# A change to a kernel

A Trainium2 kernel in raw Bass. Each change is traced through the code before it is run; then its result is given, and at the end why.

## The inputs

From the reference program:

~~~python
D_MODEL = 2048
BATCH = 1
SEQ = 256
DEPTH = 1
DEC_BATCH = 8
DEC_SEQ = 4
PAST_LEN = 2048
PAGE_SIZE = 128
HEAD_DIM = 128
NSA_WIDTH = D_MODEL // 2
NSA_HEADS = NSA_WIDTH // HEAD_DIM
NSA_KV_HEADS = 2
HPG = NSA_HEADS // NSA_KV_HEADS
KV_WIDTH = NSA_KV_HEADS * HEAD_DIM
CMP_BLOCK = 32
CMP_STRIDE = 16
SEL_BLOCK = 64
N_SELECT = 16
WINDOW = 512
FORCE_BONUS = 1e4
SEL_QBLOCK = 32
WIN_QBLOCK = 128
RWKV_WIDTH = D_MODEL - NSA_WIDTH
RWKV_HEAD_DIM = 64
RWKV_HEADS = RWKV_WIDTH // RWKV_HEAD_DIM
DECAY_LORA = 64
ICLR_LORA = 64
GATE_LORA = 128
GN_EPS = 64e-5
MIX_WIDTH = NSA_WIDTH + RWKV_WIDTH
N_GROUPS = 4
EXPERTS_PER_GROUP = 8
N_EXPERTS = N_GROUPS * EXPERTS_PER_GROUP
EXPERT_TOP_K = 2
D_EXPERT = 512
MOE_BLOCK = 64
NORM_EPS = 1e-6
NEG_INF = -1e30
Q_OFF = 0
CMP_OFF = Q_OFF + NSA_WIDTH
SLC_OFF = CMP_OFF + 2 * KV_WIDTH
WIN_OFF = SLC_OFF + 2 * KV_WIDTH
RKV_OFF = WIN_OFF + 2 * KV_WIDTH
GATE_OFF = RKV_OFF + 3 * RWKV_WIDTH
IN_WIDTH = GATE_OFF + 3 * NSA_HEADS
~~~

The reference program's inputs, by name, type and shape:

~~~text
x_prompt: float32 [1, 256, 2048]
x_sample: float32 [8, 4, 2048]
c_prompt: float32 [1, 2048]
c_sample: float32 [8, 2048]
cache_cmp_kv: float32 [1, 160, 128, 2, 2, 128]
cache_slc_kv: float32 [1, 160, 128, 2, 2, 128]
page_table: int32 [8, 16]
state_win_kv: float32 [1, 8, 512, 2, 2, 128]
state_wkv: float32 [1, 8, 16, 64, 64]
state_shift: float32 [1, 8, 2048]
w_ada: float32 [1, 2048, 12288]
b_ada: float32 [1, 12288]
norm1: float32 [1, 2048]
w_in: float32 [1, 2048, 5656]
cmp_k_w1: float32 [1, 32, 128, 128]
cmp_k_pe: float32 [1, 32, 128]
cmp_k_w2: float32 [1, 128, 128]
cmp_v_w1: float32 [1, 32, 128, 128]
cmp_v_pe: float32 [1, 32, 128]
cmp_v_w2: float32 [1, 128, 128]
mu_rkv: float32 [1, 3072]
mu_wag: float32 [1, 3, 2048]
decay_w0: float32 [1, 1024]
decay_w1: float32 [1, 2048, 64]
decay_w2: float32 [1, 64, 1024]
iclr_a0: float32 [1, 1024]
iclr_a1: float32 [1, 2048, 64]
iclr_a2: float32 [1, 64, 1024]
gate_g1: float32 [1, 2048, 128]
gate_g2: float32 [1, 128, 1024]
k_k: float32 [1, 1024]
k_a: float32 [1, 1024]
r_k: float32 [1, 16, 64]
ln_x_w: float32 [1, 1024]
ln_x_b: float32 [1, 1024]
w_out: float32 [1, 2048, 2048]
norm2: float32 [1, 2048]
w_router_group: float32 [1, 2048, 4]
b_router_group: float32 [1, 4]
w_router_expert: float32 [1, 2048, 32]
b_router_expert: float32 [1, 32]
w_gate: float32 [1, 32, 2048, 512]
w_up: float32 [1, 32, 2048, 512]
w_down: float32 [1, 32, 512, 2048]
norm_f: float32 [2048]
~~~

## The kernel

This version passes the check below. Parts that the changes do not touch are left out, as marked.

~~~python
from contextlib import ExitStack
import concourse.bass as bass
from concourse import mybir
F32 = mybir.dt.float32
I32 = mybir.dt.int32
ALU = mybir.AluOpType
ACT = mybir.ActivationFunctionType
AX = mybir.AxisListType
P = 128
D = 2048
KT = D // P
TP = 256
NB = 8
TS = 4
NS = NB * TS
NT = TP + NS
# ... lines 17 to 23 left out
RT = 8
NC = 1 + NB
# ... lines 26 to 28 left out
(C_NORM1, C_NORM2, C_MUWAG, C_MURKV, C_W0, C_A0, C_KK, C_KA, C_RK, C_LNW, C_LNB, C_NORMF, C_BADA) = (
    0, 16, 32, 80, 104, 112, 120, 128, 136, 144, 152, 160, 176)
# ... lines 31 to 35 left out
        self.sem, self.last = sem, None
# ... lines 37 to 40 left out
    def __init__(self, eng, sem, base=0):
        self.eng, self.sem, self.base, self.n = eng, sem, base, 0
# ... lines 43 to 49 left out
        self.base = self.start + i * per
    def leave(self, count):
        assert self.n == self.per, self.n
        self.base, self.n = self.start + count * self.per, 0
    def settle(self):
        self.base, self.n = self.base + self.n, 0
# ... lines 56 to 58 left out
    k.sb = lambda name, shape, dt=F32, c=ctx: c.enter_context(nc.sbuf_tensor("sb_" + name, shape, dt))
    k.right = lambda name, shape, dt, c: c.enter_context(nc.sbuf_tensor("sb_" + name, shape, dt, side="right"))
    k.sem = lambda name: ctx.enter_context(nc.semaphore(name))
    k.bank = [ctx.enter_context(nc.psum_tensor(f"bank{i}", [P, 512], F32)) for i in range(8)]
    k.steps = Steps(k.sem("dve_step"))
    k.s_norm, k.norms = [k.sem("norm_" + n) for n in ("squared", "summed", "rooted")], 0
    k.ident = k.sb("ident", [P, P])
    k.ones = k.sb("ones", [P, P])
    k.stack = k.sb("stack", [P, 32])
    k.headones = k.sb("headones", [P, P])
    k.par = k.sb("par", [P, N_PAR])
    k.eps = k.sb("eps", [P, 4])
    k.mod = k.sb("mod", [P, 96, NC])
    k.xT = k.sb("xT", [P, KT, NT])
    k.mixT = k.sb("mixT", [P, KT, NT])
    k.peb = k.sb("pe_bias", [P, 2])
    return k
def phase_start(k, A):
# ... lines 77 to 79 left out
    RING = 3
    PER = 6 * D // CH // NB
    PG = 4
    with ExitStack() as c:
        sb = lambda name, shape, dt=F32: k.sb(name, shape, dt, c)
        k.spent = []
        def sem(name):
            k.spent.append(c.enter_context(nc.semaphore(name)))
            return k.spent[-1]
# ... lines 89 to 104 left out
        s_c = sem("a_c_rows")
        s_w = [sem(f"a_w_landed{i}") for i in range(RING)]
# ... lines 107 to 121 left out
        with nc.Block() as block:
# ... lines 123 to 199 left out
            def _(pool):
# ... lines 201 to 209 left out
                pool.affine_select(out=k.ident[:, :], in_=k.ident[:, :], compare_op=ALU.not_equal, fill=1.0,
                                   base=0, pattern=[[-1, P]], channel_multiplier=1).then_inc(s_const, 1)
                pool.affine_select(out=k.headones[:, 0:64], in_=k.headones[:, 0:64], compare_op=ALU.is_ge, fill=0.0,
                                   base=63, pattern=[[0, 64]], channel_multiplier=-1).then_inc(s_const, 1)
                pool.affine_select(out=k.headones[:, 64:128], in_=k.headones[:, 64:128], compare_op=ALU.is_ge,
                                   fill=0.0, base=-64, pattern=[[0, 64]], channel_multiplier=1).then_inc(s_const, 1)
# ... lines 216 to 340 left out
        ins = pe.matmul(k.bank[7][0:n, g * P:(g + 1) * P], sil[:, 1, g * n:(g + 1) * n], w2[:, 1, :],
                        start=True, stop=True)
    ins.then_inc(s_out, 1)
def phase_norm1(k, A):
    nc = k.nc
    with ExitStack() as c:
        sb = lambda name, shape, dt=F32: k.sb(name, shape, dt, c)
# ... lines 348 to 351 left out
        s_c = k.sem("b_tile_copied")
        with nc.Block() as block:
            @block.sync
            def _(sp):
                sp.dma_start(rows[0][:, :], A["x_prompt"][0, 0:128, :]).then_inc(s_x[0], 16)
                sp.dma_start(rows[1][:, :], A["x_prompt"][0, 128:256, :]).then_inc(s_x[1], 16)
                sp.dma_start(rows[2][:, :], A["x_sample"].rearrange("b t d -> (b t) d")).then_inc(s_x[2], 16)
                sp.dma_start(rows[3][:, :], A["state_shift"][0]).then_inc(s_x[3], 16)
                for r in range(2):
                    sp.dma_start(k.w_in[r][:, :, :], A["w_in"][0].rearrange("(k p) n -> p k n", p=P)
                                 [:, :, r * 512:(r + 1) * 512]).then_inc(k.s_w_in[r], 16)
            @block.gpsimd
            def _(pool):
                for spent in k.spent:
                    pool.sem_clear(spent)
            @block.tensor
            def _(pe):
                for i in range(4):
                    pe.wait_ge(s_x[i], 16)
                for t in range(KT):
                    if t >= 4:
                        pe.wait_ge(s_c, 2 * (t - 3))
                    for i, (at, n) in enumerate(ROWS + ((NT, NB),)):
                        ins = pe.transpose(k.bank[t % 4][:, at:at + n], rows[i][0:n, t * P:(t + 1) * P],
                                           k.ident[0:n, 0:n])
                    ins.then_inc(s_t, 1)
            @block.scalar
            def _(act):
                for t in range(KT):
                    act.wait_ge(s_t, t + 1)
                    act.copy(k.xT[:, t, :], k.bank[t % 4][:, 0:NT]).then_inc(s_c, 1)
                    act.copy(k.hT[:, t, NT:NX], k.bank[t % 4][:, NT:NX]).then_inc(s_c, 1)
    norm_block(k, "b1", k.xT, k.hT, C_NORM1, 0, 16)
    with ExitStack() as c:
        last = k.sb("last_cols", [P, KT, NC], F32, c)
        last_rows = k.sb("last_rows", [NC, D], F32, c)
        s_l, s_t, s_r, s_o = k.sem("b_last_cols"), k.sem("b_last_transposed"), k.sem("b_last_rows"), k.sem("b_last_out")
        with nc.Block() as block:
            @block.vector
            def _(dve):
                dve.tensor_copy(last[:, :, 0:1], k.hT[:, :, TP - 1:TP]).then_inc(s_l, 1)
                dve.tensor_copy(last[:, :, 1:NC], k.hT[:, :, TP + TS - 1:NT:TS]).then_inc(s_l, 1)
                for q in range(4):
                    dve.wait_ge(s_t, q + 1)
                    dve.tensor_copy(last_rows[:, q * 512:(q + 1) * 512], k.bank[q][0:NC, :]).then_inc(s_r, 1)
            @block.tensor
            def _(pe):
                pe.wait_ge(s_l, 2)
                for t in range(KT):
                    ins = pe.transpose(k.bank[t // 4][0:NC, (t % 4) * P:(t % 4 + 1) * P], last[:, t, :], k.ident[:, :])
                    if t % 4 == 3:
                        ins.then_inc(s_t, 1)
            @block.sync
            def _(sp):
                sp.wait_ge(s_r, 4)
                sp.dma_start(A["shift_prompt"][0], last_rows[0:1, :]).then_inc(s_o, 16)
                sp.dma_start(A["shift_sample"][0], last_rows[1:NC, :]).then_inc(s_o, 16)
                sp.wait_ge(s_o, 32)
def norm_block(k, pfx, src, dst, gain_col, shift, scale):
    nc = k.nc
    with ExitStack() as c:
        sb = lambda name, shape: k.sb(pfx + name, shape, F32, c)
        tmp, rstd, sd, g = sb("tmp", [P, KT, NT]), sb("rstd", [P, NT]), sb("sd", [P, NT]), sb("gain", [P, KT, NC])
        s_q, s_s, s_sd = k.s_norm
        before = k.norms
# ... lines 417 to 438 left out
            def _(pe):
                for t in range(KT):
                    pe.wait_ge(s_q, before * KT + t + 1)
                    ins = pe.matmul(k.bank[0][:, 0:NT], k.ones[:, :], tmp[:, t, :], start=(t == 0), stop=(t == KT - 1))
                ins.then_inc(s_s, 1)
            @block.scalar
            def _(act):
                act.wait_ge(s_s, before + 1)
                act.activation(sd[:, :], k.bank[0][:, 0:NT], ACT.Sqrt, bias=k.eps[:, 0:1], scale=1.0 / D)\
                   .then_inc(s_sd, 1)
def phase_in(k, A):
    nc = k.nc
    CH, N_CH, RING = 512, IN_TILES * P // 512, 2
    NG = 24
    with ExitStack() as c:
        sb = lambda name, shape, dt=F32: k.sb(name, shape, dt, c)
        w = k.w_in
        wg = sb("w_in_gate", [P, KT, NG])
        s_w = k.s_w_in
# ... lines 458 to 460 left out
        s_g = k.sem("c_gates_multiplied")
# ... lines 462 to 464 left out
        with nc.Block() as block:
            @block.sync
            def _(sp):
                def load(r, n, used):
                    sp.wait_ge(s_tile, used)
                    sp.dma_start(w[r][:, :, :], w_view[:, :, bass.ds(n * CH, CH)]).then_inc(s_w[r], 16)
                sp.dma_start(wg[:, :, :], w_view[:, :, GATE_OFF:IN_W]).then_inc(s_wg, 16)
                with sp.Fori(1, FULL) as it:
                    for r in range(RING):
                        load(r, it * RING + r, (it * RING + r - RING + 1) * 4)
                load(0, FULL * RING, (FULL * RING - RING + 1) * 4)
            @block.tensor
            def _(pe):
                def chunk(r, n, landed, first=False):
                    pe.wait_ge(s_w[r], landed)
# ... lines 480 to 493 left out
                for i, (at, n) in enumerate(ROWS):
# ... lines 495 to 497 left out
                    ins.then_inc(s_g, 1)
# ... lines 499 to 510 left out
            def _(act):
                copies(act, act.copy, 0)
                for i, (at, n) in enumerate(ROWS):
                    act.wait_ge(s_g, i + 1)
                    act.activation(k.gates[0:n, i, :], k.bank[4 + i][0:n, 0:NG], ACT.Sigmoid).then_inc(s_gc, 1)
            @block.vector
            def _(dve):
                copies(dve, lambda out, in_: dve.tensor_scalar(out, in_, 1.0, None, ALU.mult), 1)
HT = 16
# ... lines 520 to 529 left out
def phase_lora(k, A):
    nc = k.nc
    with ExitStack() as c:
        sb = lambda name, shape, dt=F32: k.sb(name, shape, dt, c)
# ... lines 534 to 539 left out
        s_w, s_v, s_x = k.sem("f_lora_weights"), k.sem("f_lora_dve"), k.sem("f_mixed_input")
        s_used, s_act, s_hi, s_out = k.sem("f_tile_used"), k.sem("f_low_activated"), k.sem("f_high"), k.sem("f_high_done")
        dst = [k.dec, k.a, k.g]
        with nc.Block() as block:
            @block.sync
            def _(sp):
                for w, src in ((w1, (A["decay_w1"], A["iclr_a1"], A["gate_g1"])),):
                    for tile, s in zip(w, src):
                        sp.dma_start(tile[:, :, :], s[0].rearrange("(k p) n -> p k n", p=P)).then_inc(s_w, 16)
                for tile, s in zip(w2, (A["decay_w2"], A["iclr_a2"], A["gate_g2"])):
                    sp.dma_start(tile[:, :], s[0]).then_inc(s_w, 16)
            @block.vector
            def _(dve):
                step = Chain(dve, s_v)
                shift_differences(dve, step, dx, k.hT, slice(0, KT))
                for i in range(3):
                    for t in range(KT):
                        m = i * KT + t
                        if m >= XR:
                            dve.wait_ge(s_used, m - XR + 1)
                        mu = k.par[:, C_MUWAG + i * KT + t:C_MUWAG + i * KT + t + 1]
                        dve.scalar_tensor_tensor(out=xm[:, m % XR, :], in0=dx[:, t, :], scalar=mu, in1=k.hT[:, t, 0:NT],
                                                 op0=ALU.mult, op1=ALU.add).then_inc(s_x, 1)
            @block.tensor
            def _(pe):
                pe.wait_ge(s_w, 16 * 6)
# ... lines 566 to 581 left out
            def _(act):
# ... lines 583 to 586 left out
                for m in range(3 * RT):
# ... lines 588 to 592 left out
                    else:
                        col = (C_W0, C_A0)[i] + t
                        act.activation(dst[i][:, t, :], ps, ACT.Sigmoid, bias=k.par[:, col:col + 1]).then_inc(s_out, 1)
                act.wait_ge(s_out, 3 * RT)
                act.activation(k.dec[:, :, :], k.dec[:, :, :], ACT.Exp, scale=-0.6065306597126334).then_inc(s_out, 1)
def scan_buffers(k, c):
    sb = lambda name, shape, dt=F32: k.right(name, shape, dt, c)
# ... lines 600 to 611 left out
def scan_masks(k, pool):
    n = [0]
    def select(m, in_, op, base, pattern, cm):
        pool.affine_select(out=m, in_=in_, compare_op=op, fill=0.0, base=base, pattern=pattern,
                           channel_multiplier=cm).then_inc(k.s_masks, 1)
# ... lines 617 to 634 left out
def phase_rkv(k, A):
    nc = k.nc
    r, kx, v = (slice(i * RT, (i + 1) * RT) for i in range(3))
    with ExitStack() as c:
        sb = lambda name, shape, dt=F32: k.sb(name, shape, dt, c)
# ... lines 640 to 643 left out
        s_v, s_q, s_n, s_r = k.sem("g_dve"), k.sem("g_squares"), k.sem("g_head_sums"), k.sem("g_roots")
        with nc.Block() as block:
            @block.sync
            def _(sp):
                for b in range(NB):
                    sp.dma_start(k.state_rows[b // 2][64 * (b % 2):64 * (b % 2) + 64, :].rearrange("i (h j) -> i h j", j=64),
                                 A["state_wkv"][0, b].rearrange("h i j -> i h j")).then_inc(k.s_states, 16)
            @block.gpsimd
            def _(pool):
                scan_masks(k, pool)
            @block.vector
            def _(dve):
# ... lines 656 to 666 left out
                dve.tensor_tensor(t1, k.kk[:, :, :], k.kk[:, :, :], ALU.mult).then_inc(s_q, 1)
# ... lines 668 to 671 left out
                for t in range(RT):
                    dve.wait_ge(s_n, t + 1)
                    step(dve.tensor_scalar(t2[:, t, :], k.bank[t % 4][:, 0:NT], 1e-24, None, ALU.max))
                step(dve.tensor_tensor(k.bonus[:, :, :], R, K, ALU.mult))
                dve.tensor_tensor(k.bonus[:, :, :], k.bonus[:, :, :], bc(C_RK), ALU.mult).then_inc(s_q, 1)
                dve.wait_ge(s_r, 1)
# ... lines 678 to 680 left out
                for t in range(RT):
                    dve.wait_ge(s_n, RT + t + 1)
                    step(dve.tensor_tensor(k.bonus[:, t, :], k.bank[4 + t % 4][:, 0:NT], V[:, t, :], ALU.mult))
            @block.tensor
            def _(pe):
# ... lines 686 to 694 left out
                pe.wait_ge(s_q, 1)
                for t in range(RT):
                    if t >= 4:
                        pe.wait_ge(s_v, BEFORE + t - 3)
                    pe.matmul(k.bank[t % 4][:, 0:NT], k.headones[:, :], t1[:, t, :], start=True, stop=True)\
                        .then_inc(s_n, 1)
                pe.wait_ge(s_q, 2)
                pe.wait_ge(k.s_s0, NB)
                for t in range(RT):
                    if t >= 4:
                        pe.wait_ge(s_v, BEFORE + RT + 1 + 3 + t - 3)
                    pe.matmul(k.bank[4 + t % 4][:, 0:NT], k.headones[:, :], k.bonus[:, t, :], start=True, stop=True)\
                        .then_inc(s_n, 1)
            @block.scalar
            def _(act):
                for pair in range(NB // 2):
                    act.wait_ge(k.s_turned, pair + 1)
                    for i in range(2):
                        act.copy(k.s0[:, 4 * i:4 * i + 4, 2 * pair:2 * pair + 2, :].rearrange("p t b i -> p t (b i)"),
                                 k.bank[4 + 2 * (pair % 2) + i][:, :].rearrange("p (t n) -> p t n", t=4)).then_inc(k.s_s0, 1)
                act.wait_ge(s_v, 7 + RT)
                act.activation(t2, t2, ACT.Sqrt).then_inc(s_r, 1)
def phase_scan(k, A):
    nc = k.nc
    with ExitStack() as c:
        sb = lambda name, shape, dt=F32: k.sb(name, shape, dt, c)
# ... lines 721 to 741 left out
        s_rd, s_pr, s_mk, s_rw = (k.scan_sem("h_" + n) for n in ("hats_ready", "products", "masked", "rows_copied"))
        s_lp, s_lv = k.scan_sem("h_level_pe"), k.scan_sem("h_level_dve")
        s_xp, s_xv, s_sp, s_sv = (k.scan_sem("h_" + n) for n in ("x_pe", "x_copied", "sa_pe", "sa_copied"))
        s_tp, s_tv, s_yp, s_ya = (k.scan_sem("h_" + n) for n in ("state_pe", "state_added", "y_pe", "y_copied"))
        s_ta = k.scan_sem("h_change_added")
        s_am = k.scan_sem("h_ahat_by_sample")
        s_fold, s_dp, s_dv = k.scan_sem("h_by_sample"), k.scan_sem("h_delta_pe"), k.scan_sem("h_delta_added")
        s_op, s_oa = k.scan_sem("h_out_turned"), k.scan_sem("h_out_copied")
        bank = k.bank
# ... lines 751 to 756 left out
        with nc.Block() as block:
            @block.tensor
            def _(pe):
# ... lines 760 to 780 left out
                def level(n, i):
# ... lines 782 to 794 left out
                    if i > 0:
                        for h in range(HT):
# ... lines 797 to 799 left out
                def x_product(n):
# ... lines 801 to 808 left out
                    for h in range(HT):
# ... lines 810 to 812 left out
                    for b in range(1 if n < N_CHUNK else NB):
                        for h in range(HT):
# ... lines 815 to 818 left out
                def sa_product(n):
                    pe.wait_ge(s_lv, LEV * (n + 1))
                    pe.wait_ge(s_xv, n + 1)
                    for h in range(HT):
# ... lines 823 to 839 left out
                def y_product(n):
# ... lines 841 to 847 left out
                    for i, src in enumerate((sa, u.rows[:, 2, :, :])):
                        for h in range(HT):
# ... lines 850 to 852 left out
                    for b in range(1 if n < N_CHUNK else NB):
                        for h in range(HT):
# ... lines 855 to 891 left out
                for t in range(RT):
                    ins = pe.transpose(bank[4 + t // 4][0:64, (t % 4) * P:(t % 4 + 1) * P], states[0][:, t, :], k.ident[:, :])
                ins.then_inc(s_op, 1)
                pe.wait_ge(s_dv, RT)
                for pair in range(NB // 2):
# ... lines 897 to 899 left out
                    for t in range(RT):
                        ins = pe.transpose(bank[at + t // 4][:, (t % 4) * P:(t % 4 + 1) * P],
                                           s0[:, t, 2 * pair:2 * pair + 2, :].rearrange("p b i -> p (b i)"), k.ident[:, :])
# ... lines 903 to 929 left out
            def _(dve):
# ... lines 931 to 939 left out
                def inverse_decays(n):
                    step(dve.tensor_copy(fl(pprev)[:, 1:RT * CL], fl(pc)[:, 0:RT * CL - 1]))
                    dve.memset(pprev[:, :, seg_of(n)], 1.0)
                    step(dve.reciprocal(pinv[:, :, :], pc[:, :, :]))
# ... lines 944 to 957 left out
                def masked(n):
# ... lines 959 to 961 left out
                    over_q = lambda v: v[:, :].unsqueeze(1).to_broadcast([P, Q, CL])
# ... lines 963 to 1001 left out
                for n in range(N_CHUNK + 1):
# ... lines 1003 to 1014 left out
                    elif n == N_CHUNK - 1:
                        dve.wait_ge(s_rd, N_CHUNK + 1)
                        for t in range(RT):
                            ins = dve.tensor_tensor(ahm[:, t, :, :], u_of(N_CHUNK).ar[:, 0, t, :].unsqueeze(1).to_broadcast([P, NB, CL]),
# ... lines 1019 to 1027 left out
                    dve.tensor_tensor(new[:, :, :], new[:, :, :], u_of(n).pend[:, :].unsqueeze(2).to_broadcast([P, RT, 64]),
# ... lines 1029 to 1040 left out
                for i, (src, dst) in enumerate(((sa, sam), (u_of(N_CHUNK).rows[:, 2, :, :], vm))):
                    for q in range(Q):
                        ins = dve.tensor_tensor(dst[:, q, :, :], src[:, q, :].unsqueeze(1).to_broadcast([P, NB, 64]),
                                                k.rowb[:, :].unsqueeze(2).to_broadcast([P, NB, 64]), ALU.mult)
                    ins.then_inc(s_fold, 1)
                dve.wait_ge(s_yp, N_CHUNK + 1)
                for t in range(RT):
                    dve.wait_ge(s_dp, t + 1)
                    s0t = s0[:, t, :, :].rearrange("p b i -> p (b i)")
                    step(dve.tensor_tensor(s0t, s0t, bank[t % 4][:, :], ALU.add))
                    dve.tensor_tensor(s0[:, t, :, :], s0[:, t, :, :], pc[:, t, TS - 1:CL:TS].unsqueeze(2)
                                      .to_broadcast([P, NB, 64]), ALU.mult).then_inc(s_dv, 1)
            @block.sync
            def _(sp):
                sp.dma_start(A["win_kv_sample"][0, :, 0:WINL - TS].rearrange("b s kv g d -> b (s kv g d)"),
                             A["state_win_kv"][0, :, TS:WINL].rearrange("b s kv g d -> b (s kv g d)")).then_inc(k.s_kept, 16)
                with nc.allow_non_contiguous_dma(reason="small router weights"):
                    for i, w in enumerate(k.wrt):
                        for at, n, src in ((0, NGRP, A["w_router_group"]), (NGRP, NEXP, A["w_router_expert"])):
                            sp.dma_start(w[:, :, at:at + n], src[0].rearrange("(k p) n -> p k n", p=P)[:, i * KT // 2:(i + 1) * KT // 2, :])                                .then_inc(k.s_wrt, 16)
                sp.wait_ge(s_oa, 2)
                sp.dma_start(A["wkv_prompt"][0, 0].rearrange("h i j -> i h j"),
                             x_rows[0:64, :].rearrange("i (h j) -> i h j", j=64)).then_inc(k.s_state_out, 16)
                for pair in range(NB // 2):
                    sp.wait_ge(s_oa, 4 + 2 * pair)
                    for b in range(2):
                        sp.dma_start(A["wkv_sample"][0, 2 * pair + b].rearrange("h i j -> i h j"),
                                     k.state_rows[pair][64 * b:64 * b + 64, :].rearrange("i (h j) -> i h j", j=64))\
                            .then_inc(k.s_state_out, 16)
def phase_groupnorm(k, A):
# ... lines 1071 to 1120 stand in the diff
NCP = TP // CS - 1
NCS = PAST // CS - 1
CMP_T, SLC_T, WIN_T = 8, 12, 16
SELB, TOPK = 64, 16
NSEL = PAST // SELB + 1
WINL = 512
ROW = 512
KVW = 256
FAR = 1.0e33
def phase_rows(k, A, c):
    nc = k.nc
    k.dtok, k.dcmp = k.sb("d_tok", [P, TP], F32, c), k.sb("d_cmp", [P, 2, NCP], F32, c)
    k.slope, k.rowok = k.sb("neg_slopes", [P, HEADS], F32, c), k.sb("row_has_block", [P, 1], F32, c)
    k.s_rows_zero = k.sem("j_zero")
    dtok, dcmp, slope = k.dtok, k.dcmp, k.slope
    with ExitStack() as own:
        w1, w2 = k.sb("cp_w1", [P, 2, CB, P], F32, own), k.sb("cp_w2", [P, 2, P], F32, own)
        sil, far = k.sb("cp_silu", [P, 2, 2 * NCP], F32, own), k.sb("d_far", [P, TP], F32, own)
        s_t, s_c, s_w = k.sem("j_transposed"), k.sem("j_copied"), k.sem("q_weights")
        s_pre, s_sil, s_out, s_kv = (k.sem(n) for n in ("q_pre", "q_silu", "q_multiplied", "q_done"))
        s_i = k.sem("m_iota")
        s_tab, s_tm = k.sem("n_table"), k.sem("n_tables_made")
        with nc.Block() as block:
            @block.sync
            def _(sp):
                sp.dma_start(k.ptab, A["page_table"].rearrange("b n -> (b n)").rearrange("(o n) -> o n", o=1)
                             .to_broadcast([P, NB * N_PAGES])).then_inc(s_tab, 16)
                for i, (a, b) in enumerate(((A["cmp_k_w1"], A["cmp_k_w2"]), (A["cmp_v_w1"], A["cmp_v_w2"]))):
                    sp.dma_start(w1[:, i, :, :], a[0].rearrange("s d e -> d s e")).then_inc(s_w, 16)
                    sp.dma_start(w2[:, i, :], b[0]).then_inc(s_w, 16)
            @block.gpsimd
            def _(pool):
                for spent in k.scan_spent:
                    pool.sem_clear(spent)
                pool.iota(dtok[:, :], pattern=[[-1, TP]], base=P, channel_multiplier=1,
                          allow_small_or_imprecise_dtypes=True).then_inc(s_i, 1)
                pool.iota(dcmp[:, :, :], pattern=[[P, 2], [-CS, NCP]], base=-(CB - 1), channel_multiplier=1,
                          allow_small_or_imprecise_dtypes=True).then_inc(s_i, 1)
                for h in range(HEADS):
                    ins = pool.memset(slope[:, h:h + 1], -2.0 ** (-8.0 * (h + 1) / HEADS))
                ins.then_inc(s_i, 1)
                pool.affine_select(out=k.rowok[:, :], in_=k.ones[:, 0:1], compare_op=ALU.is_ge, fill=0.0, base=-(CB - 1),
                                   pattern=[[0, 1]], channel_multiplier=1).then_inc(s_i, 1)
                f = dict(allow_small_or_imprecise_dtypes=True)
                pool.iota(k.t64[:, :, :], pattern=[[-1, 4], [-4, 16]], base=0, channel_multiplier=0, **f).then_inc(s_tm, 1)
                pool.iota(k.blkb[:, :], pattern=[[-SELB, NSEL - 1]], base=PAST, channel_multiplier=0, **f).then_inc(s_tm, 1)
                pool.iota(k.b_w[:, :, :], pattern=[[-1, 4], [-4, P]], base=WINL, channel_multiplier=0, **f).then_inc(s_tm, 1)
                pool.iota(k.b_c[:, :], pattern=[[-CS, NCS]], base=PAST - (CB - 1), channel_multiplier=0, **f).then_inc(s_tm, 1)
                pool.iota(k.b_new[:, :, :], pattern=[[16, 2], [-1, NS]], base=0, channel_multiplier=0, **f).then_inc(s_tm, 1)
                pool.iota(k.rowi[:, 0:1], pattern=[[0, 1]], base=0, channel_multiplier=1).then_inc(s_tm, 1)
                pool.memset(k.qz[:, :, :, :], 0.0).then_inc(s_tm, 1)
                pool.memset(k.forced[:, :], 0.0).then_inc(s_tm, 1)
                pool.affine_select(out=k.over[:, :], in_=k.ones[0:NCS, 0:NSEL], compare_op=ALU.is_ge, fill=0.0,
                                   base=SELB - 1, pattern=[[SELB, NSEL]], channel_multiplier=-CS).then_inc(s_tm, 1)
# ... lines 1175 to 1177 left out
                pool.affine_select(out=k.over[:, :], in_=k.over[:, :], compare_op=ALU.is_ge, fill=0.0, base=CB - 1,
                                   pattern=[[-SELB, NSEL]], channel_multiplier=CS).then_inc(s_tm, 1)
            @block.tensor
            def _(pe):
                for i, (at, n) in enumerate(ROWS):
                    for q in range(3):
                        m = 3 * i + q
                        if m >= 6:
                            pe.wait_ge(s_c, m - 5)
                        for j in range(4):
                            ins = pe.transpose(k.bank[m % 6][0:n, j * P:(j + 1) * P],
                                               k.pT[:, CMP_T + 4 * q + j, at:at + n], k.ident[:, :])
                        ins.then_inc(s_t, 1)
                pe.wait_ge(s_w, 64)
                pe.wait_ge(s_c, 6)
# ... lines 1193 to 1197 left out
            def _(act):
                for i in range(2):
                    act.wait_ge(s_pre, i + 1)
                    act.activation(sil[:, i, :], k.bank[4 + i][:, 0:2 * NCP], ACT.Silu, bias=k.peb[:, i:i + 1])\
                        .then_inc(s_sil, 1)
            @block.vector
            def _(dve):
                for i, (at, n) in enumerate(ROWS):
                    for q in range(3):
# ... lines 1207 to 1210 left out
                        dve.tensor_copy(k.kvrows[0:n, i, q * ROW:(q + 1) * ROW], k.bank[m % 6][0:n, :]).then_inc(s_c, 1)
                dve.wait_ge(s_i, 4)
# ... lines 1213 to 1224 left out
def write_rows(k, A, sp, prefetch):
    s_o, s_gate = k.sem("j_written"), k.sem("j_gates_written")
    n_out = [0]
    def out(dst, src, **how):
        sp.dma_start(dst, src, **how).then_inc(s_o, 16)
# ... lines 1230 to 1251 left out
def phase_attend_prompt(k, A):
    nc = k.nc
    with ExitStack() as c:
        sb = lambda name, shape, dt=F32: k.sb(name, shape, dt, c)
# ... lines 1256 to 1262 left out
        s_q, s_s, s_b, s_e, s_f = (k.sem("m_" + n) for n in ("q_scaled", "scored", "max", "exp", "factors"))
        s_n, s_t, s_c, s_o, s_m = (k.sem("m_" + n) for n in ("normed", "turned", "copied", "summed", "written"))
        with nc.Block() as block:
            @block.sync
            def _(sp):
                def prefetch():
                    load_kc(k, sp, 0)
                    for m in range(4):
                        load_window(k, A, sp, m)
                write_rows(k, A, sp, prefetch)
            @block.gpsimd
            def _(pool):
                pool.memset(k.zero_rows, 0.0).then_inc(k.s_rows_zero, 1)
                for m in range(4, N_UNITS):
                    load_pages(k, A, pool, m)
                pool.affine_select(out=earlier_table(k),
                                   in_=k.ones[:, 0:1].unsqueeze(2).to_broadcast([P, NSEL, NSEL]),
                                   compare_op=ALU.is_gt, fill=0.0, base=0, pattern=[[1, NSEL], [-1, NSEL]],
                                   channel_multiplier=0).then_inc(k.s_earlier, 1)
            @block.tensor
            def _(pe):
                def scores(h):
                    g = h // HPG
                    pe.wait_ge(s_q, h + 1)
                    pe.wait_ge(s_b, 2 * h)
# ... lines 1288 to 1293 left out
                def turned(h):
                    for t in range(2):
                        pe.wait_ge(s_n, 2 * h + t + 1)
                        v = s_[h % 2][t]
                        out_c = (k.bank[4][0:NCP, 2 * P:3 * P], k.bank[7][0:NCP, 0:P])[t]
                        pe.transpose(out_c, v[:, 0:NCP], k.ident[:, :])
                        for j in range(2 * NK[t] // P):
                            ins = pe.transpose(k.bank[4 + t][:, j * P:(j + 1) * P], v[:, 16 + j * P:16 + (j + 1) * P],
                                               k.ident[:, :])
                        ins.then_inc(s_t, 1)
                def values(h):
                    g = h // HPG
                    if h:
                        pe.wait_ge(s_m, h)
                    for t in range(2):
                        pe.wait_ge(s_c, 2 * h + t + 1)
# ... lines 1310 to 1324 left out
            def _(act):
                def exps(h):
                    i = h % 2
                    for t in range(2):
                        act.wait_ge(s_b, 2 * h + t + 1)
                        v = s_[i][t]
                        for n, (a, b) in enumerate(((0, NCP), (16, 16 + NK[t]), (16 + NK[t], 16 + 2 * NK[t]))):
                            ins = act.activation(v[:, a:b], v[:, a:b], ACT.Exp, bias=mx[:, i, t, n:n + 1],
                                                 accum_out=sm[:, i, t, n:n + 1])
                        ins.then_inc(s_e, 1)
                def normed(h):
                    i = h % 2
                    for t in range(2):
                        act.wait_ge(s_f, 2 * h + t + 1)
                        for n in range(2):
                            part = s_[i][t][:, 16 + n * NK[t]:16 + (n + 1) * NK[t]]
                            ins = act.activation(part, part, ACT.Copy, scale=fac[:, i, t, 1 + n:2 + n])
                        ins.then_inc(s_n, 1)
# ... lines 1343 to 1348 left out
            def _(dve):
                step = k.steps.chain(dve)
                def scaled(h):
                    dve.tensor_scalar(q[h % 2][:, :], k.pT[:, h, 0:TP], SCALE, None, ALU.mult).then_inc(s_q, 1)
                def biased(h):
                    i = h % 2
                    for t in range(2):
# ... lines 1356 to 1363 left out
                        dve.tensor_reduce(mx[:, i, t, 1:3], v[:, 16:16 + 2 * nk].rearrange("p (a n) -> p a n", a=2),
                                          AX.X, ALU.max, negate=True).then_inc(s_b, 1)
                def factors(h):
                    i = h % 2
                    for t in range(2):
                        dve.wait_ge(s_e, 2 * h + t + 1)
                        step(dve.reciprocal(fac[:, i, t, :], sm[:, i, t, :]))
# ... lines 1371 to 1377 left out
                def copied(h):
                    for t in range(2):
                        dve.wait_ge(s_t, 2 * h + t + 1)
                        dve.tensor_copy(ptc[0:NCP, t, :], (k.bank[4][0:NCP, 2 * P:3 * P], k.bank[7][0:NCP, 0:P])[t])
                        dve.tensor_copy(pt[t][:, :], k.bank[4 + t][:, 0:2 * NK[t]]).then_inc(s_c, 1)
                def written(h):
                    dve.wait_ge(s_o, h + 1)
                    dve.tensor_scalar(k.mixT[:, h, 0:TP], k.bank[6][:, 0:TP], 1.0, None, ALU.mult).then_inc(s_m, 1)
# ... lines 1386 to 1403 left out
    sb = lambda name, shape, dt=F32: k.right(name, shape, dt, c)
# ... lines 1405 to 1420 left out
        ins = dve.tensor_copy(k.pidx[own, :], k.ptab[own].rearrange("p (n j) -> p n j", j=P // TPR)[:, :, j])
# ... lines 1422 to 1482 left out
def phase_attend_samples(k, A):
    nc = k.nc
    with ExitStack() as c:
        sb = lambda name, shape, dt=F32: k.sb(name, shape, dt, c)
# ... lines 1487 to 1490 left out
        s_c, s_n = sb("s_cmp", [P, NCS]), sb("s_new", [P, 2, NS])
# ... lines 1492 to 1497 left out
        before = earlier_table(k)
# ... lines 1499 to 1519 left out
        with nc.Block() as block:
            @block.gpsimd
            def _(pool):
                for m in range(N_UNITS, 4 * N_TURN):
                    if m // 4 % (N_CH + 1):
                        pool.wait_ge(s_av, (m - N_UNITS) // 4 + 1)
                        load_pages(k, A, pool, m)
            @block.sync
            def _(sp):
                load_vc(k, sp, 0)
                sp.wait_ge(s_pre, SCORED)
                load_kc(k, sp, 1)
                sp.wait_ge(s_pav, 1)
                load_vc(k, sp, 1)
                for m in range(4 * (N_CH + 1), 4 * (N_CH + 1) + 4):
                    sp.wait_ge(s_av, (m - N_UNITS) // 4 + 1)
                    load_window(k, A, sp, m)
                for n in range(3):
                    sp.wait_ge(s_av, N_TURN - 2 + n)
                    load_w_out(k, A, sp, n)
# ... lines 1540 to 1702 left out
            def _(dve):
# ... lines 1704 to 1729 left out
                def pre_bias(s):
# ... lines 1731 to 1735 left out
                    dve.tensor_reduce(mx[:, s, C_WNEW:C_SNEW + 1], s_n[:, :, :], AX.X, ALU.max, negate=True).then_inc(s_dve, 1)
                def pre_norm(s):
                    dve.wait_ge(s_ce, s + 1)
                    step(dve.reciprocal(rec[:, s:s + 1], sm[:, s, C_CMP:C_CMP + 1]))
                    dve.tensor_scalar(s_c[:, :], s_c[:, :], rec[:, s:s + 1], None, ALU.mult).then_inc(s_dve, 1)
# ... lines 1741 to 1836 left out
            def _(sp):
                sp.wait_ge(s_tile, 4)
                load_w_out(k, A, sp, 3)
            @block.tensor
            def _(pe):
                for m in range(KT):
                    n = m // 4
                    if m % 4 == 0:
                        pe.wait_ge(k.s_w_out[n], 64)
                    if m >= 4:
                        pe.wait_ge(s_add, m - 3)
                    for t in range(KT):
                        ins = pe.matmul(k.bank[m % 4][:, 0:NT], w_out_at(k, n, t)[:, (m % 4) * P:(m % 4 + 1) * P],
                                        k.mixT[:, t, :], start=(t == 0), stop=(t == KT - 1))
                    ins.then_inc(s_tile, 1)
            @block.vector
            def _(dve):
                inner = k.steps.chain(dve)
                for m in range(KT):
                    dve.wait_ge(s_tile, m + 1)
                    ps = k.bank[m % 4]
                    add_gated(k, dve, inner, m, ps[:, 0:TP], ps[:, TP:NT], 32, part[:, m % 2, :]).then_inc(s_add, 1)
# ... lines 1859 to 1866 left out
NL = NGRP + NEXP
# ... lines 1868 to 1871 left out
def phase_route(k, A):
    nc = k.nc
    with ExitStack() as c:
        sb = lambda name, shape, dt=F32: k.sb(name, shape, dt, c)
        w, bias = (lambda t: k.wrt[2 * t // KT][:, t % (KT // 2), :]), sb("router_bias", [P, NL])
        L = sb("logits", [P, NTT, NL])
        tri = sb("earlier", [P, P])
# ... lines 1879 to 1885 left out
        s_w, s_i, s_rows = k.sem("r_bias_landed"), k.sem("r_constants"), k.sem("r_rows_copied")
        s_l, s_e, s_rank, s_p = (k.sem("r_logits"), k.sem("r_exps"), k.sem("r_ranks"),
                                      k.sem("r_rows_transposed"))
        s_v1, s_v2, s_m = k.sem("r_group_max"), k.sem("r_best_two"), k.sem("r_chosen")
        s_z = k.sem("r_sample_rows_zeroed")
        with nc.Block() as block:
            @block.sync
            def _(sp):
                sp.wait_ge(s_i, 1)
                sp.dma_start(bias[0:1, 0:NGRP], A["b_router_group"]).then_inc(s_w, 16)
                sp.dma_start(bias[0:1, NGRP:NL], A["b_router_expert"]).then_inc(s_w, 16)
                load_expert(k, A, sp, 0)
            @block.gpsimd
            def _(pool):
# ... lines 1900 to 1913 left out
                pool.affine_select(out=tri[:, :], in_=k.ones[:, :], compare_op=ALU.is_gt, fill=0.0, base=0,
                                   pattern=[[1, P]], channel_multiplier=-1).then_inc(s_i, 1)
# ... lines 1916 to 2011 left out
    sb = lambda name, shape: k.sb(name, shape, F32, c)
# ... lines 2013 to 2015 left out
    step = k.steps.chain(dve)
# ... lines 2017 to 2023 left out
        step(dve.scalar_tensor_tensor(out=nb[:, :], in0=cnt, scalar=j * SLOTS + 0.5, in1=nb[:, :], op0=ALU.is_gt,
                                      op1=ALU.add))
# ... lines 2026 to 2069 left out
def phase_moe(k, A):
    nc = k.nc
    with ExitStack() as c:
        sb = lambda name, shape, dt=F32: k.sb(name, shape, dt, c)
        wg, wu, wd, s_w = k.wg, k.wu, k.wd, k.s_we
# ... lines 2075 to 2094 left out
        s_c, s_cc = k.sem("u_given_back"), k.sem("u_added")
        s_extra = k.sem("u_extra_blocks_made")
        bank = k.bank
# ... lines 2098 to 2101 left out
        def both(eng, turn, last=None):
# ... lines 2103 to 2112 left out
        with nc.Block() as block:
            @block.sync
            def _(sp):
                def load(n, b, e):
                    load_expert(k, A, sp, e, lambda i: sp.wait_ge((s_half, s_gu, s_yh, s_y)[i], 2 * n + b))
                load(0, 1, 1)
                with sp.Fori(1, NEXP // 2) as n:
                    for b in range(2):
                        load(n, b, 2 * n + b)
                sp.wait_ge(s_extra, 1)
                with sp.If(sp.value_load(k.expert[0:1, N_BLK:N_BLK + 1], min_val=0, max_val=N_OVER) > 0):
                    with sp.Fori(NEXP // 2, N_BLK // 2) as n:
                        for b in range(2):
                            load(n, b, sp.value_load(k.expert[0:1, bass.ds(2 * n + b, 1)], min_val=0, max_val=NEXP - 1))
# ... lines 2127 to 2224 left out
            def _(pool):
                def gather(m, fresh=False):
                    pool.wait_ge(s_ix, 4 * m + 4)
                    if not fresh:
                        pool.wait_ge(s_x, 4 * m)
                    pool.indirect_dma_start(rows, None, k.h2_dram[:, :], bass.IndirectOffsetOnAxis(ap=index[:, 0:1], axis=0),
                                            bounds_check=NT - 1, oob_is_err=False).then_inc(s_gx, 16)
                pool.wait_ge(k.s_h2, 16 * NTT)
                gather(0, True)
                for m in range(1, NEXP // 2 + 1):
                    gather(m)
                pool.wait_ge(s_extra, 1)
                with pool.If(pool.value_load(k.expert[0:1, N_BLK:N_BLK + 1], min_val=0, max_val=N_OVER) > 0):
                    for m in range(NEXP // 2 + 1, N_BLK // 2 + 1):
                        gather(m)
# ... lines 2240 to 2322 left out
def phase_final(k, A):
    nc = k.nc
    with ExitStack() as c:
        sb = lambda name, shape, dt=F32: k.sb(name, shape, dt, c)
        sq, part = sb("f_squares", [P, KT, NT]), sb("f_gated", [P, 2, NS])
        rstd, sd = sb("f_rstd", [P, NT]), sb("f_root", [P, NT])
        rows = k.h2rows
        s_q, s_s, s_sd = k.s_norm
        before = k.norms
        s_n = k.sem("f_normed")
        s_t, s_o = k.sem("f_transposed"), k.sem("f_out")
        s_r = [k.sem("f_rows_act"), k.sem("f_rows_dve")]
# ... lines 2335 to 2342 left out
            def _(dve):
                step = k.steps.chain(dve)
                for m in range(KT):
                    step(add_gated(k, dve, step, m, k.acc[:, m, 0:TP], k.acc[:, m, TP:NT], 80, part[:, m % 2, :]))
                    dve.tensor_tensor(sq[:, m, :], k.xT[:, m, :], k.xT[:, m, :], ALU.mult).then_inc(s_q, 1)
                dve.wait_ge(s_sd, before + 1)
                step(dve.reciprocal(rstd[:, :], sd[:, :]))
                for m in range(KT):
                    dve.scalar_tensor_tensor(out=k.acc[:, m, :], in0=k.xT[:, m, :], scalar=k.par[:, C_NORMF + m:C_NORMF + m + 1],
                                             in1=rstd[:, :], op0=ALU.mult, op1=ALU.mult).then_inc(s_n, 1)
                copies(dve, dve.tensor_copy, 1)
# ... lines 2354 to 2371 left out
            def _(act):
                act.wait_ge(s_s, before + 1)
                act.activation(sd[:, :], k.bank[0][:, 0:NT], ACT.Sqrt, bias=k.eps[:, 0:1], scale=1.0 / D)\
                   .then_inc(s_sd, 1)
                copies(act, act.copy, 0)
            @block.sync
            def _(sp):
                out = (A["y_prompt"][0, 0:P, :], A["y_prompt"][0, P:TP, :], A["y_sample"].rearrange("b t d -> (b t) d"))
                for i, (_, r) in enumerate(ROWS):
                    for p in range(2):
                        sp.wait_ge(s_r[p], 2 * (i + 1))
                    sp.dma_start(out[i], rows[0:r, i, :]).then_inc(s_o, 16)
                sp.wait_ge(s_o, 16 * NTT)
                sp.wait_ge(k.s_kept, 16)
def step_kernel(nc, A):
    with ExitStack() as ctx:
# ... lines 2388 to 2393 left out
        k.bonus, k.y = k.mixT[:, RT:KT, :], k.mixT[:, 0:RT, :]
        with ExitStack() as mid:
# ... lines 2396 to 2413 left out
            def scan_sem(name):
                k.scan_spent.append(scan_sems.enter_context(nc.semaphore(name)))
                return k.scan_spent[-1]
# ... lines 2417 to 2490 left out
~~~

## The check

Each version is built for the chip and then run in the instruction-level simulator with its race detector on. The run must end, and the outputs must be finite and agree with the reference within bounds. A version can fail by a data race, a semaphore race, a deadlock, NaN or inf, wrong values, a read of memory that it has not written, or a refusal by the build. The simulator fills memory that was never written with NaN and refuses most reads of bytes that still belong to an earlier tile. The race detector takes semaphore waits and drains, with what follows from them, as order. Queue order serves between TensorE's matmuls and transposes, except in the row-tile case below; on another engine it does not order a compute instruction's write after an earlier compute instruction's read, whatever the distance. It also counts as data races, when nothing orders them, two engines on one PSUM bank and 32-partition quadrant, reads included; two matmuls from different row tiles of one tiling mode into one bank and quadrant; and two Pool instructions in which different Q7 cores both read or both write the same 16 partitions, the cores being counted from each operand's start partition. A wait on an engine's compute instruction covers its earlier compute instructions. Most reads of SBUF or PSUM bytes last written under another tensor's name are refused, padding included.

## Change 1, to the kernel above

~~~diff
--- before.py
+++ after.py
@@ -1071,50 +1071,78 @@
     nc = k.nc
     with ExitStack() as c:
         sb = lambda name, shape, dt=F32: k.sb(name, shape, dt, c)
-        sq, sd = sb("gn_square", [P, RT, NT]), sb("gn_root", [P, RT, NT])
-        s_m, s_c, s_q, s_n, s_r, s_v = (k.sem(n) for n in ("i_means", "i_centred", "i_squared", "i_variances",
-                                                            "i_roots", "i_dve"))
+        sq, centre = sb("gn_square", [P, RT, NT]), sb("gn_centre", [P, P])
+        gather, spread, root = sb("gn_gather", [P, RT, HT]), sb("gn_spread", [HT, RT, P]), sb("gn_root", [HT, NT])
+        s_c, s_e, s_m, s_g, s_q, s_n, s_r, s_i, s_b, s_w, s_a, s_v = (k.scan_sem(n) for n in (
+            "i_centre_made", "i_rows_made", "i_centred", "i_gated", "i_squared", "i_variances", "i_roots", "i_inverse",
+            "i_spread", "i_scaled", "i_bonus_gated", "i_dve"))
         with nc.Block() as block:
             @block.sync
             def _(sp):
                 sp.wait_ge(k.s_state_out, 16 * (NB + 1))
+            @block.gpsimd
+            def _(pool):
+                how = dict(compare_op=ALU.is_ge, fill=0.0)
+                pool.affine_select(out=gather[:, :, :], in_=k.ones[:, :].rearrange("p (t h) -> p t h", t=RT), base=0,
+                                   pattern=[[P, RT], [-64, HT]], channel_multiplier=1, **how).then_inc(s_e, 1)
+                pool.wait_ge(s_e, 1)
+                pool.affine_select(out=gather[:, :, :], in_=gather[:, :, :], base=63, pattern=[[-P, RT], [64, HT]],
+                                   channel_multiplier=-1, **how).then_inc(s_e, 1)
+                pool.affine_select(out=spread[:, :, :], in_=k.ones[0:HT, :].unsqueeze(1).to_broadcast([HT, RT, P]), base=0,
+                                   pattern=[[P, RT], [1, P]], channel_multiplier=-64, **how).then_inc(s_e, 1)
+                pool.wait_ge(s_e, 3)
+                pool.affine_select(out=spread[:, :, :], in_=spread[:, :, :], base=63, pattern=[[-P, RT], [-1, P]],
+                                   channel_multiplier=64, **how).then_inc(s_e, 1)
             @block.tensor
             def _(pe):
+                pe.wait_ge(s_c, 1)
                 for t in range(RT):
                     if t >= 4:
-                        pe.wait_ge(s_c, t - 3)
-                    pe.matmul(k.bank[t % 4][:, 0:NT], k.headones[:, :], k.y[:, t, :], start=True, stop=True)\
-                        .then_inc(s_m, 1)
+                        pe.wait_ge(s_q, t - 3)
+                        pe.wait_ge(s_g, t - 3)
+                    pe.matmul(k.bank[t % 4][:, 0:NT], centre[:, :], k.y[:, t, :], start=True, stop=True).then_inc(s_m, 1)
+                pe.wait_ge(s_e, 2)
                 for t in range(RT):
                     pe.wait_ge(s_q, t + 1)
-                    if t >= 4:
-                        pe.wait_ge(s_r, t - 3)
-                    pe.matmul(k.bank[4 + t % 4][:, 0:NT], k.headones[:, :], sq[:, t, :], start=True, stop=True)\
-                        .then_inc(s_n, 1)
+                    ins = pe.matmul(k.bank[4][0:HT, 0:NT], gather[:, t, :], sq[:, t, :], start=(t == 0), stop=(t == RT - 1))
+                ins.then_inc(s_n, 1)
+                pe.wait_ge(s_e, 4)
+                pe.wait_ge(s_i, 1)
+                for t in range(RT):
+                    if t >= 3:
+                        pe.wait_ge(s_w, t - 2)
+                    pe.matmul(k.bank[5 + t % 3][:, 0:NT], spread[:, t, :], root[:, :], start=True, stop=True).then_inc(s_b, 1)
             @block.scalar
             def _(act):
                 for t in range(RT):
-                    act.wait_ge(s_n, t + 1)
-                    act.activation(sd[:, t, :], k.bank[4 + t % 4][:, 0:NT], ACT.Sqrt, bias=k.eps[:, 1:2],
-                                   scale=1.0 / 64).then_inc(s_r, 1)
+                    act.wait_ge(s_m, t + 1)
+                    act.activation(sq[:, t, :], k.bank[t % 4][:, 0:NT], ACT.Square).then_inc(s_q, 1)
+                act.wait_ge(s_n, 1)
+                act.activation(root[:, :], k.bank[4][0:HT, 0:NT], ACT.Sqrt, bias=k.eps[0:HT, 1:2], scale=1.0 / 64).then_inc(s_r, 1)
             @block.vector
             def _(dve):
-                step = Chain(dve, s_v)
+                def bonus_gated(t):
+                    dve.scalar_tensor_tensor(out=k.bonus[:, t, :], in0=k.bonus[:, t, :], scalar=k.par[:, C_LNB + t:C_LNB + t + 1],
+                                             in1=k.g[:, t, :], op0=ALU.add, op1=ALU.mult).then_inc(s_a, 1)
+                dve.scalar_tensor_tensor(out=centre[:, :], in0=k.headones[:, :], scalar=-1.0 / 64, in1=k.ident[:, :],
+                                         op0=ALU.mult, op1=ALU.add).then_inc(s_c, 1)
                 for t in range(RT):
                     dve.wait_ge(s_m, t + 1)
-                    dve.scalar_tensor_tensor(out=k.y[:, t, :], in0=k.bank[t % 4][:, 0:NT], scalar=-1.0 / 64,
-                                             in1=k.y[:, t, :], op0=ALU.mult, op1=ALU.add).then_inc(s_c, 1)
-                    dve.wait_ge(s_c, t + 1)
-                    dve.tensor_tensor(sq[:, t, :], k.y[:, t, :], k.y[:, t, :], ALU.mult).then_inc(s_q, 1)
-                dve.wait_ge(s_r, RT)
-                step(dve.reciprocal(sd[:, :, :], sd[:, :, :]))
-                step(dve.tensor_tensor(k.y, k.y, sd[:, :, :], ALU.mult))
+                    dve.scalar_tensor_tensor(out=k.y[:, t, :], in0=k.bank[t % 4][:, 0:NT], scalar=k.par[:, C_LNW + t:C_LNW + t + 1],
+                                             in1=k.g[:, t, :], op0=ALU.mult, op1=ALU.mult).then_inc(s_g, 1)
+                for t in range(4):
+                    bonus_gated(t)
+                dve.wait_ge(s_r, 1)
+                dve.reciprocal(root[:, :], root[:, :]).then_inc(s_i, 1)
+                for t in range(4, RT):
+                    bonus_gated(t)
+                dve.wait_ge(s_g, RT)
+                dve.wait_ge(s_a, RT)
                 for t in range(RT):
-                    ins = dve.tensor_scalar(k.y[:, t, :], k.y[:, t, :], k.par[:, C_LNW + t:C_LNW + t + 1],
-                                            k.par[:, C_LNB + t:C_LNB + t + 1], ALU.mult, ALU.add)
-                step(ins)
-                step(dve.tensor_tensor(k.y, k.y, k.bonus, ALU.add))
-                step(dve.tensor_tensor(k.mixT[:, RT:KT, :], k.y, k.g[:, :, :], ALU.mult))
+                    dve.wait_ge(s_b, t + 1)
+                    dve.tensor_tensor(k.y[:, t, :], k.y[:, t, :], k.bank[5 + t % 3][:, 0:NT], ALU.mult).then_inc(s_w, 1)
+                    dve.wait_ge(s_w, t + 1)
+                    dve.tensor_tensor(k.mixT[:, RT + t, :], k.bonus[:, t, :], k.y[:, t, :], ALU.add)
 CB, CS = 32, 16
 PAST, PAGE = 2048, 128
 N_PAGES = PAST // PAGE
~~~

### Trace

1. The diff has one region, inside `phase_groupnorm`.
   - Allocation: `sq` stays [128, 8, 288]. `sd` is dropped. `centre` [128,128], `gather` [128,8,16], `spread` [16,8,128] and `root` [16,288] are new. Twelve semaphores come from `k.scan_sem` in place of six from `k.sem`.
   - Pool: a new block makes `gather` and `spread` by four `affine_select`, counted on `s_e`.
   - PE: centring matmuls go to banks 0-3, an accumulation to bank 4 (16 partitions), spreads to banks 5-7.
   - ACT: `Square` from banks 0-3 into `sq`, then one `Sqrt` into `root`.
   - DVE: makes `centre`, writes `k.y` from banks 0-3, updates `k.bonus`, inverts `root`, then does the final multiply and add into `mixT`.

2. Allocation. Per partition the old pair took 2 x 8 x 288 x 4 = 18432 bytes. The new set takes 9216 + 512 + 512 + 4096 + 1152 = 15488 bytes, so space shrinks. The semaphore lines: `k.scan_spent.append(scan_sems.enter_context(nc.semaphore(name)))`, cleared in `phase_rows` by `pool.sem_clear(spent)`. The point where `scan_sems` is closed is among the left-out lines, so nothing is concluded from it.

3. Pool constants. First select: keep where p + 128t - 64h >= 0. Second: keep where 63 - p - 128t + 64h >= 0. For t = 0, p = 70: h = 1 gives 6 and 57, so it is kept; h = 0 gives 70 and -7, so it is zeroed. For t = 7, p = 127: the flat row is 1023 and h = 15 gives 63 and 0, kept. Thus `gather` selects h = (128t + p) // 64. `spread` uses the same two inequalities with h on the partition axis.
   Is each in-place second pass ordered? `pool.wait_ge(s_e, 1)` stands before the second and `pool.wait_ge(s_e, 3)` before the fourth. The third writes another tensor, and its operands start at partition 0 like the others, so core k serves the same partitions. PE's `wait_ge(s_e, 2)` and `wait_ge(s_e, 4)` match the finished tables because the increments come from one engine. Closed.

4. `centre`. It is `headones * (-1/64) + ident`, both SBUF, both starting at partition 0, written before PE's `pe.wait_ge(s_c, 1)`. It is symmetric, so lhsT.T @ y is y minus the head mean. The inputs come from `phase_start`, under their own names. Closed.

5. Banks 0-3, first trip. PE writes bank 0 with t = 0 and increments `s_m` to 1. Two engines then wait on that same value:
   - ACT: `act.wait_ge(s_m, t + 1)`, then `act.activation(sq[:, t, :], k.bank[t % 4][:, 0:NT], ACT.Square)`, a read of bank 0, partitions 0-127, columns 0-287.
   - DVE: `dve.wait_ge(s_m, t + 1)`, then `scalar_tensor_tensor(out=k.y[:, t, :], in0=k.bank[t % 4][:, 0:NT], ...)`, a read of the same bank, partitions and columns.

   Does anything order these two reads? ACT's stream before its first `Square` holds only the wait on `s_m`; it never waits on `s_g`. DVE's stream before its first bank read holds the making of `centre` and the wait on `s_m`; it never waits on `s_q`. Both increments go to PE only. So both reads become free at `s_m` = 1, with no path from one to the other.

6. Middle and last trips. At t = 4, PE waits `s_q` >= 1 and `s_g` >= 1 before rewriting bank 0. That orders PE against both readers, yet not the readers against each other. At t = 7, bank 3 is written after `s_q` >= 4 and `s_g` >= 4; then `s_m` = 8 frees ACT and DVE together again. All eight trips have the unordered pair in all four quadrants.
   Could two reads be harmless? The Trainium skill's PSUM page states that two engines on one bank and quadrant at once collide, ScalarE read against VectorE read included, with wrong data mostly returned to the readers. The check counts such pairs as data races, reads included. The old code had only DVE read banks 0-3 and only ACT read banks 4-7, so the pairing is new with this diff.

7. Other hazards of the same loop. DVE overwrites `k.y[:, t, :]`, which the matmul of trip t read; `s_m` = t + 1 covers that read. `sq[:, t, :]` is read by PE after `pe.wait_ge(s_q, t + 1)`. Both close.

8. Bank 4. Eight matmuls accumulate into 16 partitions, start at t = 0 and stop at t = 7, incrementing `s_n` once. ACT reads after `act.wait_ge(s_n, 1)`. `gather[:, t, :]` is [128,16] and `sq` [128,288], so the shapes fit and one bank holds the 1152 bytes. `k.eps[0:HT, 1:2]` matches the 16 output partitions.

9. `root`. ACT writes it (`s_r` = 1), DVE inverts it in place after `dve.wait_ge(s_r, 1)`, and PE reads it after `pe.wait_ge(s_i, 1)`. Spread matmuls contract over 16 partitions into 128. At t = 3, bank 5 is reused after `s_w` >= 1; at t = 7, bank 6 after `s_w` >= 5, the reader t = 4 of bank 6. DVE is the only reader of banks 5-7. No conflict there.

10. Last DVE loop. `dve.wait_ge(s_g, RT)` and `dve.wait_ge(s_a, RT)` cover the earlier writes of `k.y` and `k.bonus`. Each product is waited for by `dve.wait_ge(s_w, t + 1)`, then the add writes `mixT[:, RT + t, :]`, which is `k.bonus[:, t, :]` itself, elementwise. The algebra gives c·rstd·w·g + (bonus + b)·g, the old formula regrouped. Values agree.

11. Deadlock. PE's first loop needs ACT and DVE progress on trip t - 4, and neither of them waits on anything later than `s_m` there. The `s_n`, `s_r`, `s_i` chain runs one way, and in the spread loop PE's wait on `s_w` needs only DVE's progress on trip t - 3. No cycle is found, and the printed operands put at most one PSUM input into each VectorE instruction.

12. Weighing. The arithmetic, the semaphore counts visible and the operand shapes all hold. The one fault is the ACT and DVE reads of bank t % 4, both released by `s_m` >= t + 1 and unordered on every schedule from t = 0. It precedes any effect on later values. The forecast is a data race on a PSUM bank. The residual doubt is only about the left-out semaphore lifetime.

Verdict before the run: it fails with a data race (chance of passing: 3 in 100).

### Result

The version failed with a data race.

~~~text
PsumBankConflict: PSUM bank conflict (core 0): Activation READ(bank0) and the earlier DVE READ(bank0) both use PSUM bank 0, partitions 0-31, and nothing orders them: the earlier instruction is DVE instruction #633 and engine Activation is only synchronized with DVE instructions through #632.
Prior Instruction I-8029 : DVE TensorScalarPtr wait:S[i_centred]>=1 out=[dt.float32@sb_mixT_set:[[4608, 128], [1, 288]]] in=[dt.float32@bank0_set:[[512, 128], [1, 288]], dt.float32@sb_par_set+144:[[272, 128], [1, 1]], dt.float32@sb_g_gate_set:[[2304, 128], [1, 288]]] op0=AluOpType.mult reverse0=False op1=AluOpType.mult reverse1=False apply_transpose=False is_tensor_scalar_addr=False is_scalar_tensor_tensor=True is_tensor_tensor_scan=False negate_second_output=False  update:S[i_gated]++1
Current Instruction I-8008 : ACT Activation wait:S[i_centred]>=1 out=[dt.float32@sb_gn_square_set:[[2304, 128], [1, 288]]] in=[dt.float32@bank0_set:[[512, 128], [1, 288]], 0, 1, 0] func=ActivationFunctionType.Square  update:S[i_squared]++1
~~~

## Trying a fix

Step 5 found this fault. The current `Square` (I-8008) and the earlier DVE read I-8029, #633, both read `bank0` after only `S[i_centred]>=1`, which is `s_m`. ACT needs `s_g`, updated by I-8029, before each read; banks 4-7 have no such pair.

~~~diff
--- before.py
+++ after.py
@@ -1117,4 +1117,5 @@
                 for t in range(RT):
                     act.wait_ge(s_m, t + 1)
+                    act.wait_ge(s_g, t + 1)
                     act.activation(sq[:, t, :], k.bank[t % 4][:, 0:NT], ACT.Square).then_inc(s_q, 1)
                 act.wait_ge(s_n, 1)
~~~

Each ACT read of bank t % 4 now follows the DVE read of trip t, and PE still waits for both before rewriting the bank. DVE waits for ACT only at `s_r`, after all eight `s_g` increments, so no cycle arises. No tile or semaphore is added and no arithmetic changes. The remaining risk is a fault that the first one hid, likely in the left-out lifetime of the `scan_sem` semaphores. Chance of passing: 88 in 100.

The patched version passed the check.

The run confirms that waiting for `s_g` before each `Square` orders the two readers, and it shows no fault in the semaphore lifetimes that the forecast guessed at; the patched version was not run on a chip. The patch cures the fault and gives up only the overlap of the two reads of one trip. A DVE wait on `s_q` would serve too. The kept `s_m` wait adds nothing.

## Why change 1 failed

The rule that decides the case is the check's: two engines on one PSUM bank and quadrant need an order between them, reads included. Before the change one engine alone read each of these banks, so a wait on the matmul's increment was enough.

A chip could give wrong data as well: the Trainium skill's PSUM page has a ScalarE read together with a VectorE read raise `PSUM_COLLISION`. This kernel was not run on a chip.

The trace in hindsight. Steps 5 and 6 decided it, and the message and the passing run bear them out. One sentence of step 5 is false in a detail: "Both increments go to PE only" overlooks `dve.wait_ge(s_g, RT)`, which step 10 quotes. That is DVE's wait on its own increment, after all its reads of banks 0-3, so the conclusion of step 5 stands. The recount agrees: 18432 bytes before and 15488 after; bank 6 at t = 7, freed by `s_w` >= 5; sums 6, 57, 70, -7 in the selects. Step 2 left the lifetime of `scan_sems` open, resting on left-out lines. The patched version keeps the same twelve semaphores and the same arithmetic, and the check found no fault in either. The progress argument of step 11 holds with the added wait. DVE's first loop waits on nothing that ACT increments directly. Through PE's `pe.wait_ge(s_q, t - 3)`, which the fix's "DVE waits for ACT only at `s_r`" leaves out, it depends on ACT's trip t - 4, and that trip needs only DVE's read of trip t - 4, which is already issued, so no cycle arises.

To carry over. When a change gives a second engine a read in a PSUM bank and quadrant that another engine also reads, check that a wait, direct or through a chain of other waits, orders the two reads. A shared wait on the matmul, or a later matmul waiting on both, leaves them unordered.
